# A change to a kernel

A Trainium2 kernel in Tile for eight cores. Each change is traced through the code before it is run; then its result is given, and at the end why.

## The inputs

From the reference program:

~~~python
D_MODEL = 1024
BATCH = 1
SEQ = 2048
DEPTH = 1
MEM_LEN = 256
HEAD_DIM = 64
CHUNK = 128
A_GROUPS = 4
A_WIDTH = D_MODEL // 2
A_GROUP_W = A_WIDTH // A_GROUPS
SWA_HEADS = 4
SWA_KV_HEADS = 2
SWA_WIDTH = SWA_HEADS * HEAD_DIM
SWA_KV_WIDTH = SWA_KV_HEADS * HEAD_DIM
WINDOW = 128
MEM_HEADS = 4
MEM_WIDTH = MEM_HEADS * HEAD_DIM
MIX_WIDTH = A_WIDTH + SWA_WIDTH + MEM_WIDTH
IN_WIDTH = 2 * A_WIDTH + SWA_WIDTH + 2 * SWA_KV_WIDTH + MEM_WIDTH + MIX_WIDTH
N_BUCKETS = 32
MAX_DISTANCE = 128
EPS = 1e-6
NEG = -1e30
kernel_name = "hymba_gmlp_swa_sink_memxattn_layer"
_drawn_inputs = setup_float32
def setup_float32(seed: int = 0) -> dict:
    key = jax.random.key(0)
    ks = jax.random.split(key, 16)
    f32 = jnp.float32
    x = jax.random.normal(ks[0], (BATCH, SEQ, D_MODEL), f32)
    mem = jax.random.normal(ks[1], (BATCH, MEM_LEN, D_MODEL), f32)
    pre_norm_g = 1.0 + 0.05 * jax.random.normal(ks[2], (DEPTH, D_MODEL), f32)
    post_norm_g = 1.0 + 0.05 * jax.random.normal(ks[3], (DEPTH, D_MODEL), f32)
    mem_norm_g = 1.0 + 0.05 * jax.random.normal(ks[4], (DEPTH, D_MODEL), f32)
    w_in = jax.random.normal(ks[5], (DEPTH, D_MODEL, IN_WIDTH), f32) * D_MODEL ** -0.5
    w_mem_kv = jax.random.normal(ks[6], (DEPTH, D_MODEL, 2 * MEM_WIDTH), f32) * D_MODEL ** -0.5
    v_norm_g = 1.0 + 0.05 * jax.random.normal(ks[7], (DEPTH, A_WIDTH), f32)
    v_norm_b = 0.02 * jax.random.normal(ks[8], (DEPTH, A_WIDTH), f32)
    w_spatial = jax.random.normal(ks[9], (DEPTH, A_GROUPS, CHUNK, CHUNK), f32) * CHUNK ** -0.5
    b_spatial = 1.0 + 0.1 * jax.random.normal(ks[10], (DEPTH, A_GROUPS, CHUNK), f32)
    attn_sinks = 0.5 * jax.random.normal(ks[11], (DEPTH, SWA_HEADS), f32)
    rel_bias = 0.5 * jax.random.normal(ks[12], (N_BUCKETS, SWA_HEADS), f32)
    w_out = jax.random.normal(ks[13], (DEPTH, MIX_WIDTH, D_MODEL), f32) * MIX_WIDTH ** -0.5
    return {"x": x, "mem": mem, "pre_norm_g": pre_norm_g, "post_norm_g": post_norm_g,
            "mem_norm_g": mem_norm_g, "w_in": w_in, "w_mem_kv": w_mem_kv,
            "v_norm_g": v_norm_g, "v_norm_b": v_norm_b, "w_spatial": w_spatial,
            "b_spatial": b_spatial, "attn_sinks": attn_sinks, "rel_bias": rel_bias,
            "w_out": w_out}
def setup_float32(seed=0):
    import zlib
    import numpy as np
    out = dict(_drawn_inputs(seed))
    spreads = {}
    factors = {'mem_norm_g': 8.0,
     'v_norm_g': 16.544,
     'v_norm_b': 42.891,
     'attn_sinks': 64.0,
     'b_spatial': 5.411,
     'rel_bias': 8.0}
    for name, (base, spread) in spreads.items():
        noise = np.random.default_rng([zlib.crc32(name.encode()), seed]).standard_normal(out[name].shape)
        drawn = base * np.exp(spread * noise) if base else spread * noise
        out[name] = __import__('jax').numpy.asarray(drawn.astype(out[name].dtype))
    for name, factor in factors.items():
        out[name] = (out[name] * factor).astype(out[name].dtype)
    return out
def setup_inputs():
    return {k: jnp.asarray(v).astype(jnp.bfloat16) for k, v in setup_float32(0).items()}
~~~

## The kernel

This version passes the check below.

~~~python
import numpy as np
import ml_dtypes
import concourse.bass as bass
import concourse.tile as tile
from concourse import mybir
from concourse.libnrt import PhysicalAddress
from concourse.replica_groups import logical_to_physical_core_id
from concourse.kernels.custom_comms.operand import get_peer_info
BF = mybir.dt.bfloat16
F32 = mybir.dt.float32
ACT = mybir.ActivationFunctionType
ALU = mybir.AluOpType
AX = mybir.AxisListType
EPS = 1e-6
NEG = -1e30
EIGHT = ("core_a", "core_b", "hbm")
GROUPS = [list(range(8))]
def input_shard_spec():
    return {
        "x": (None, EIGHT, None),
        "w_mem_kv": (None, None, EIGHT),
    }
def _bucket_table():
    i = np.arange(384)
    dist = 255 - i
    n = np.maximum(dist, 0)
    large = 16 + (np.log(np.maximum(n, 1) / 16) / np.log(128 / 16) * 16).astype(np.int32)
    large = np.minimum(large, 31)
    b = np.where(n < 16, n, large)
    valid = (dist >= 0) & (dist < 128)
    t = np.zeros((33, 384), np.float32)
    t[b, i] = valid
    t[32] = np.where(valid, 0.0, NEG)
    return t.astype(ml_dtypes.bfloat16)
def _const_pack():
    c = np.zeros((128, 384), np.float32)
    c[:, :128] = np.eye(128)
    c[:, 128:256] = 0.5 * np.triu(np.ones((128, 128)))
    c[:, 256:] = np.eye(128)[::-1]
    return c.astype(ml_dtypes.bfloat16)
def kernel(tc, ins, outs):
    nc = tc.nc
    out = outs[0]
    x, mem = ins["x"], ins["mem"]
    w_in, w_out, w_mkv = ins["w_in"], ins["w_out"], ins["w_mem_kv"]
    cpack_d = nc.inline_tensor(_const_pack(), "cpack")
    btab_d = nc.inline_tensor(_bucket_table(), "btab")
    flag_np = np.zeros((8, 128), np.float32)
    flag_np[0, :] = NEG
    flag_d = nc.inline_tensor(flag_np, "firstflag")
    e_d = nc.dram_tensor("bias_e", [4 * 384], BF)
    with (
        tc.sbuf_pool(name="sb", bufs=1) as sb,
        tc.sbuf_pool(name="wk", bufs=2) as wk,
        tc.psum_pool(name="ps", bufs=1) as ps,
    ):
        def bank(shape=(128, 512), dt=F32):
            return ps.tile(list(shape), dt, tag="bank", bufs=8, name="bank")
        KV = sb.tile([128, 3, 256], BF, name="KV")
        mkr = sb.tile([128, 8, 2, 64], BF, name="mkr")
        recv = sb.tile([128, 2, 8, 1024], BF, name="recv")
        obuf = sb.tile([128, 2, 1024], BF, name="obuf")
        with tc.collective(
            replica_groups=GROUPS,
            shared_outs=[KV[:, 0, :], mkr[:], recv[:]],
            sems=16,
        ) as cc, tc.manual_schedule():
            s_halo, s_mkv = cc.sems[0], cc.sems[1]
            s_out = [cc.sems[2:9], cc.sems[9:16]]
            small = sb.tile([128, 8], F32, name="small")
            nc.vector.memset(small[:], 1.0)
            warm = sb.tile([128, 512], BF, name="warm")
            nc.vector.memset(warm[:], 1.0)
            rel = sb.tile([33, 4], BF, name="rel")
            nc.vector.memset(rel[32:33, :], 1.0)
            mhalf = sb.tile([128, 8], F32, name="mhalf")
            nc.gpsimd.memset(mhalf[:], -0.5)
            halfs = sb.tile([1, 128], BF, name="halfs")
            nc.gpsimd.memset(halfs[:], 0.5)
            xt = sb.tile([128, 2, 1024], BF, name="xt")
            cpack = sb.tile([128, 384], BF, name="cpack_s")
            rows = sb.tile([16, 128], BF, name="rows")
            btab = sb.tile([33, 384], BF, name="btab_s")
            nc.sync.dma_start(xt[:, 0, :], x[0, 0:128, :])
            nc.scalar.dma_start(cpack[:], cpack_d[:])
            nc.sync.dma_start(xt[:, 1, :], x[0, 128:256, :])
            nc.scalar.activation(small[:], small[:], ACT.Ln)
            nc.scalar.activation(small[:], small[:], ACT.Exp)
            nc.sync.dma_start(rows[0:8, :], ins["pre_norm_g"][0, :].rearrange("(a b) -> a b", b=128))
            nc.sync.dma_start(rows[8:16, :], ins["mem_norm_g"][0, :].rearrange("(a b) -> a b", b=128))
            nc.sync.dma_start(rel[0:32, :], ins["rel_bias"][:, :])
            nc.sync.dma_start(btab[:], btab_d[:])
            ident = cpack[:, 0:128]
            tri = cpack[:, 128:256]
            flip = cpack[:, 256:384]
            wv = w_in[0].rearrange("(k p) c -> p k c", p=128)
            w_s = {}
            def load_w(name, c0, c1, gate=None):
                tl = sb.tile([128, 8, c1 - c0], BF, name="w_" + name)
                if gate is not None:
                    nc.vector.tensor_copy(tl[0:1, 0, 0:1], gate)
                nc.sync.dma_start(tl[:], wv[:, :, c0:c1])
                w_s[name] = tl
            load_w("kv", 1280, 1536)
            memt = sb.tile([128, 2, 1024], BF, name="memt")
            nc.sync.dma_start(memt[:], mem[0].rearrange("(t p) c -> p t c", p=128))
            wm = sb.tile([128, 8, 64], BF, name="wm")
            nc.sync.dma_start(wm[:], w_mkv[0].rearrange("(k p) c -> p k c", p=128))
            load_w("q", 1024, 1280)
            wp = bank()
            for i in range(8):
                nc.tensor.matmul(wp[:], warm[:, 0:128], warm[:], start=True, stop=True)
            ss = sb.tile([128, 8], F32, name="ss")
            rx = sb.tile([128, 4], F32, name="rx")
            junk = sb.tile([128, 512], BF, name="junk")
            junk2 = sb.tile([128, 512], BF, name="junk2")
            def squares(src, c):
                nc.scalar.activation(junk[:], src[:, 0:512], ACT.Square, accum_out=ss[:, 2 * c:2 * c + 1])
                nc.vector.tensor_tensor_reduce(junk2[:], src[:, 512:1024], src[:, 512:1024], 1.0, 1024 * EPS,
                                               ALU.mult, ALU.add, ss[:, 2 * c + 1:2 * c + 2])
            def rsqrt(o, a, b):
                nc.scalar.activation(o, a, ACT.Ln, bias=b)
                nc.scalar.activation(o, o, ACT.Exp, scale=-0.5)
            gcol = sb.tile([128, 16], F32, name="gcol")
            xT = sb.tile([128, 8, 256], BF, name="xT")
            diag = sb.tile([128, 2, 128], BF, name="diag")
            def xscale(t):
                nc.vector.tensor_scalar(diag[:, t], ident, rx[:, t:t + 1], 32.0, ALU.mult, ALU.mult)
                ps_ = [bank((128, 4, 128)) for _ in range(2)]
                for k in range(8):
                    nc.tensor.matmul(ps_[k // 4][:, k % 4, :], xt[:, t, k * 128:(k + 1) * 128], diag[:, t],
                                     start=True, stop=True)
                return ps_
            def xevac(t, ps_):
                ts = slice(t * 128, (t + 1) * 128)
                nc.vector.tensor_tensor(xT[:, 0:4, ts], ps_[0][:],
                                        gcol[:, 0:4].unsqueeze(2).to_broadcast([128, 4, 128]), ALU.mult)
                nc.vector.tensor_scalar(xT[:, 4, ts], ps_[1][:, 0, :], gcol[:, 4:5], None, ALU.mult)
                for k in range(5, 8):
                    nc.scalar.activation(xT[:, k, ts], ps_[1][:, k - 4, :], ACT.Copy, scale=gcol[:, k:k + 1])
            gcol_p = bank((128, 16), BF)
            ep = bank((4, 384))
            es = sb.tile([4, 384], BF, name="es")
            brev = sb.tile([128, 4, 256], BF, name="brev")
            squares(xt[:, 0, :], 0)
            rsqrt(rx[:, 0:1], ss[:, 0:1], ss[:, 1:2])
            nc.tensor.transpose(gcol_p[:], rows[:], ident[0:16, 0:16])
            nc.tensor.matmul(ep[:], rel[:], btab[:], start=True, stop=True)
            px0 = xscale(0)
            squares(xt[:, 1, :], 1)
            rsqrt(rx[:, 1:2], ss[:, 2:3], ss[:, 3:4])
            nc.vector.tensor_copy(gcol[:], gcol_p[:])
            nc.vector.tensor_copy(es[:], ep[:])
            px1 = xscale(1)
            nc.gpsimd.dma_start(e_d[:].rearrange("(h i) -> h i", h=4), es[:])
            xevac(0, px0)
            xevac(1, px1)
            nc.sync.dma_start(brev[:], bass.AP(e_d[:].tensor, 0, [[1, 128], [384, 4], [1, 256]]))
            load_w("v0", 512, 768)
            load_w("v1", 768, 1024)
            sink = sb.tile([128, 4], BF, name="sink")
            nc.sync.dma_start(sink[:], ins["attn_sinks"][0:1, :].to_broadcast([128, 4]))
            pid = nc.sync.partition_id()
            flag = sb.tile([128, 1], F32, name="flag")
            nc.sync.dma_start(flag[:], flag_d[bass.ds(pid, 1), :].rearrange("a p -> p a"))
            def projT(wt, nblk, c0=0):
                p = bank((128, nblk, 256))
                for b in range(nblk):
                    for k in range(8):
                        nc.tensor.matmul(p[:, b, :], wt[:, k, c0 + b * 128:c0 + (b + 1) * 128], xT[:, k, :],
                                         start=(k == 0), stop=(k == 7))
                return p
            pk = projT(w_s["kv"], 1)
            nc.vector.tensor_copy(KV[:, 1:3, 0:128], pk[:, 0, :].rearrange("p (t c) -> p t c", t=2))
            pv = bank((128, 2, 128))
            for t in range(2):
                for k in range(8):
                    nc.tensor.matmul(pv[:, t, :], xT[:, k, t * 128:(t + 1) * 128], w_s["kv"][:, k, 128:256],
                                     start=(k == 0), stop=(k == 7))
            pmt = []
            for t in range(2):
                p = bank((128, 8, 128), BF)
                for k in range(8):
                    nc.tensor.transpose(p[:, k, :], memt[:, t, k * 128:(k + 1) * 128], ident)
                pmt.append(p)
            wqp = sb.tile([128, 8, 256], BF, name="wqp")
            qT = sb.tile([128, 2, 256], BF, name="qT")
            wmg = sb.tile([128, 8, 64], BF, name="wmg")
            memT = sb.tile([128, 8, 256], BF, name="memT")
            mkv = sb.tile([128, 2, 64], BF, name="mkv")
            nc.gpsimd.tensor_tensor(wmg[:], wm[:], gcol[:, 8:16].unsqueeze(2).to_broadcast([128, 8, 64]), ALU.mult)
            squares(memt[:, 0, :], 2)
            squares(memt[:, 1, :], 3)
            nc.scalar.activation(KV[:, 1:3, 128:256], pv[:], ACT.Copy, scale=0.5)
            for b, eng in ((0, nc.vector), (1, nc.gpsimd)):
                eng.tensor_copy(wqp[:, :, b * 128:(b + 1) * 128].rearrange("p k (a d) -> p k a d", a=2),
                                w_s["q"][:].rearrange("p k (a b d) -> p b k a d", a=2, b=2)[:, b])
            for t in range(2):
                nc.vector.tensor_copy(memT[:, 0:4, t * 128:(t + 1) * 128], pmt[t][:, 0:4, :])
                nc.scalar.copy(memT[:, 4:8, t * 128:(t + 1) * 128], pmt[t][:, 4:8, :])
            for t in range(2):
                rsqrt(rx[:, 2 + t:3 + t], ss[:, 4 + 2 * t:5 + 2 * t], ss[:, 5 + 2 * t:6 + 2 * t])
            pq = projT(wqp, 2)
            p = bank((128, 2, 64))
            for t in range(2):
                for k in range(8):
                    nc.tensor.matmul(p[:, t, :], memT[:, k, t * 128:(t + 1) * 128], wmg[:, k, :],
                                     start=(k == 0), stop=(k == 7))
            nc.scalar.activation(qT[:], pq[:], ACT.Copy, scale=0.125)
            for t in range(2):
                nc.vector.tensor_scalar(mkv[:, t, :], p[:, t, :], rx[:, 2 + t:3 + t], 16.0, ALU.mult, ALU.mult)
            def phys(core):
                return PhysicalAddress.from_phys(logical_to_physical_core_id(core, 0))
            for arm in tc.SwitchCoreId([mybir.EngineType.Pool], n=128):
                r = arm.logical % 8
                base = arm.logical - r
                def send(dst, o, i, sem):
                    peer = get_peer_info(arm.pa, phys(base + dst))
                    cc.remote_dma(o, i, remote_sem=sem, pid=peer.peer_pid,
                                  routing_id=peer.peer_routing_id, dma_engine_mask=peer.peer_dma_mask)
                def incs(src):
                    return get_peer_info(phys(base + src), arm.pa).peer_dma_mask.bit_count()
                send((r + 1) % 8, KV[:, 0, :], KV[:, 2, :], s_halo)
                for d in range(1, 8):
                    send((r + d) % 8, mkr[:, r], mkv[:], s_mkv)
                nc.gpsimd.tensor_copy(mkr[:, r], mkv[:])
                cc.wait_inc(s_halo, incs((r + 7) % 8), acquire=[KV[:, 0, :]])
                cc.wait_inc(s_mkv, sum(incs((r + d) % 8) for d in range(1, 8)), acquire=[mkr[:]])
            load_w("u0", 0, 256, gate=mkv[0:1, 1, 0:1])
            load_w("u1", 256, 512)
            wsp = sb.tile([128, 4, 128], BF, name="wsp")
            nc.sync.dma_start(wsp[:], ins["w_spatial"][0].rearrange("g t s -> t g s"))
            vg_bc = sb.tile([128, 512], BF, name="vg_bc")
            nc.sync.dma_start(vg_bc[:], ins["v_norm_g"][0:1, :].to_broadcast([128, 512]))
            vb_bc = sb.tile([128, 512], BF, name="vb_bc")
            nc.sync.dma_start(vb_bc[:], ins["v_norm_b"][0:1, :].to_broadcast([128, 512]))
            bsp = sb.tile([1, 512], BF, name="bsp")
            nc.sync.dma_start(bsp[:], ins["b_spatial"][0:1].rearrange("a g t -> a (g t)"))
            load_w("mq", 1536, 1792)
            load_w("z0", 1792, 2304)
            load_w("z1", 2304, 2816)
            wo = sb.tile([128, 8, 1024], BF, name="wo")
            wov = w_out[0].rearrange("(k p) c -> p k c", p=128)
            for h in range(2):
                nc.sync.dma_start(wo[:, h * 4:h * 4 + 4, :], wov[:, h * 4:h * 4 + 4, :])
            pg32 = sb.tile([128, 1024], BF, name="pg32")
            nc.sync.dma_start(pg32[:], ins["post_norm_g"][0:1, :].to_broadcast([128, 1024]))
            mqT = sb.tile([128, 2, 256], BF, name="mqT")
            mkT = sb.tile([128, 2, 256], BF, name="mkT")
            bias = sb.tile([128, 2, 4, 256], BF, name="bias")
            sinkf = sb.tile([128, 4], F32, name="sinkf")
            oT = sb.tile([128, 4, 256], BF, name="oT")
            class Attn:
                def __init__(self, t, is_swa):
                    self.t, self.is_swa = t, is_swa
                    self.order = [0, 1, 2, 3] if is_swa else [0, 2, 1, 3]
                    n = ("s" if is_swa else "m") + str(t)
                    self.P = sb.tile([128, 4, 256], BF, name="P" + n)
                    self.st = sb.tile([128, 16], F32, name="st" + n)
                    self.r = sb.tile([128, 4], BF, name="r" + n)
                    self.PT = sb.tile([128, 4, 2, 128], BF, name="PT" + n)
                    if is_swa:
                        self.L = sb.tile([128, 4, 256], F32, name="L" + n)
                def scores(self):
                    ts = slice(self.t * 128, (self.t + 1) * 128)
                    self.S = [bank((128, 2, 256)) for _ in range(2)]
                    for b in range(2):
                        for a in range(2):
                            if self.is_swa:
                                nc.tensor.matmul(self.S[a][:, b, :], qT[64 * a:64 * a + 64, b, ts],
                                                 KV[64 * a:64 * a + 64, self.t:self.t + 2, 0:128], start=True, stop=True)
                            else:
                                nc.tensor.matmul(self.S[a][:, b, :], mqT[64 * a:64 * a + 64, b, ts],
                                                 mkT[64 * a:64 * a + 64, b, :], start=True, stop=True)
                def top(self):
                    st = self.st
                    if self.is_swa:
                        for i, h in enumerate(self.order):
                            nc.vector.tensor_tensor_reduce(self.L[:, i, :], self.S[i // 2][:, i % 2, :], bias[:, self.t, h, :],
                                                           1.0, sinkf[:, h:h + 1], ALU.add, ALU.max, st[:, 12 + i:13 + i])
                        nc.vector.tensor_scalar(st[:, 0:4], st[:, 12:16], -1.0, None, ALU.mult)
                        nc.vector.tensor_tensor(st[:, 8:12], sinkf[:], st[:, 0:4], ALU.add)
                    else:
                        for a in range(2):
                            nc.vector.tensor_reduce(st[:, 2 * a:2 * a + 2], self.S[a][:], AX.X, ALU.max, negate=True)
                def exps(self):
                    st = self.st
                    for i in range(4):
                        src = self.L[:, i, :] if self.is_swa else self.S[i // 2][:, i % 2, :]
                        nc.scalar.activation(self.P[:, i, :], src, ACT.Exp, bias=st[:, i:i + 1],
                                             accum_out=st[:, 4 + i:5 + i])
                    if self.is_swa:
                        nc.scalar.activation(st[:, 8:12], st[:, 8:12], ACT.Exp)
                def norm(self):
                    st = self.st
                    if self.is_swa:
                        nc.vector.tensor_tensor(st[:, 4:8], st[:, 4:8], st[:, 8:12], ALU.add)
                    with nc.allow_low_precision("the probabilities are bf16"):
                        nc.vector.reciprocal(self.r[:], st[:, 4:8])
                    nc.vector.tensor_tensor(self.P[:], self.P[:], self.r[:].unsqueeze(2).to_broadcast([128, 4, 256]), ALU.mult)
                def trans(self):
                    pt = bank((128, 4, 2, 128), BF)
                    for i in range(4):
                        for j in range(2):
                            nc.tensor.transpose(pt[:, i, j, :], self.P[:, i, j * 128:(j + 1) * 128], ident)
                    nc.vector.tensor_copy(self.PT[:, 0:2], pt[:, 0:2])
                    nc.scalar.copy(self.PT[:, 2:4], pt[:, 2:4])
                def values(self):
                    t = self.t
                    o = bank((128, 2, 128))
                    for h in range(4):
                        i = self.order.index(h)
                        for j in range(2):
                            if self.is_swa:
                                vsrc = KV[:, t + j, 128 + (h // 2) * 64:192 + (h // 2) * 64]
                            else:
                                vsrc = mkr[:, 4 + h, j, :]
                            nc.tensor.matmul(o[64 * (h % 2):64 * (h % 2) + 64, h // 2, :], vsrc, self.PT[:, i, j, :],
                                             start=(j == 0), stop=(j == 1))
                    blk = 0 if self.is_swa else 2
                    nc.scalar.copy(oT[:, blk:blk + 2, t * 128:(t + 1) * 128], o[:])
            vn = sb.tile([128, 2, 4, 128], BF, name="vn")
            gv = sb.tile([128, 2, 4, 128], BF, name="gv")
            lst = sb.tile([128, 2, 4, 6], F32, name="lst")
            lmv = sb.tile([128, 2, 4, 2], F32, name="lmv")
            lrs = sb.tile([128, 2, 4], F32, name="lrs")
            def av_half(p, t, h):
                for k in range(8):
                    nc.tensor.matmul(p[:, h * 256:(h + 1) * 256], xT[:, k, t * 128:(t + 1) * 128],
                                     w_s["v%d" % h][:, k, :], start=(k == 0), stop=(k == 7))
            def ln_stats(t):
                for g in range(4):
                    nc.vector.bn_stats(lst[:, t, g, :], gv[:, t, g, :])
                for g in range(4):
                    nc.vector.bn_aggr(lmv[:, t, g, :], lst[:, t, g, :])
                nc.vector.tensor_scalar(lrs[:, t], lmv[:, t, :, 1], EPS, None, ALU.add)
                nc.gpsimd.tensor_tensor(lrs[:, t], lrs[:, t], mhalf[:, 0:4], ALU.pow)
            def ln_apply(t):
                for g in range(4):
                    nc.vector.tensor_scalar(vn[:, t, g, :], gv[:, t, g, :], lmv[:, t, g, 0:1], lrs[:, t, g:g + 1],
                                            ALU.subtract, ALU.mult)
                vf = vn[:, t].rearrange("p g c -> p (g c)")
                nc.gpsimd.tensor_tensor(vf, vf, vg_bc[:], ALU.mult)
                nc.gpsimd.tensor_tensor(vf, vf, vb_bc[:], ALU.add)
            s1, s0 = Attn(1, True), Attn(0, True)
            m1, m0 = Attn(1, False), Attn(0, False)
            bp = [bank((128, 2, 256)) for _ in range(2)]
            for hh in range(2):
                nc.tensor.matmul(bp[hh][:], flip, brev[:, 2 * hh:2 * hh + 2, :], start=True, stop=True)
            nc.vector.tensor_copy(bias[:, 1, 0:2], bp[0][:])
            nc.scalar.copy(bias[:, 1, 2:4], bp[1][:])
            for hh in range(2):
                nc.scalar.activation(bias[:, 0, 2 * hh:2 * hh + 2, 0:128], bp[hh][:, :, 0:128], ACT.Identity,
                                     bias=flag[:, 0:1])
            nc.gpsimd.tensor_copy(sinkf[:], sink[:])
            nc.gpsimd.tensor_copy(bias[:, 0, :, 128:256], bias[:, 1, :, 128:256])
            s1.scores()
            s0.scores()
            s1.top()
            s1.exps()
            s0.top()
            s0.exps()
            pav = [bank(), bank()]
            for h in range(2):
                for t in range(2):
                    av_half(pav[t], t, h)
            for t in range(2):
                nc.scalar.activation(gv[:, t], pav[t][:].rearrange("p (g c) -> p g c", g=4), ACT.Gelu_apprx_tanh)
            s1.norm()
            s0.norm()
            mk2 = sb.tile([128, 2, 4, 64], BF, name="mk2")
            nc.vector.tensor_copy(mk2[:].rearrange("p t r c -> p r t c"), mkr[:, 0:4])
            ln_stats(0)
            uT = sb.tile([128, 4, 256], BF, name="uT")
            p = projT(w_s["u0"], 2)
            nc.scalar.activation(uT[:, 0:2, :], p[:], ACT.Gelu_apprx_tanh)
            s1.trans()
            p = projT(w_s["u1"], 2)
            nc.scalar.activation(uT[:, 2:4, :], p[:], ACT.Gelu_apprx_tanh)
            s0.trans()
            s1.values()
            pm = bank((128, 2, 256), BF)
            for a in range(2):
                for t in range(2):
                    nc.tensor.transpose(pm[:, a, t * 128:(t + 1) * 128], mk2[:, t, 2 * a:2 * a + 2, :], ident)
            nc.vector.tensor_copy(mkT[:], pm[:])
            ln_stats(1)
            ln_apply(0)
            p = projT(w_s["mq"], 2)
            nc.vector.tensor_scalar(mqT[:], p[:], 0.25, None, ALU.mult)
            s0.values()
            m0.scores()
            m0.top()
            m0.exps()
            m1.scores()
            ln_apply(1)
            wspT = sb.tile([128, 4, 128], BF, name="wspT")
            p = bank((128, 4, 128), BF)
            for g in range(4):
                nc.tensor.transpose(p[:, g, :], wsp[:, g, :], ident)
            nc.vector.tensor_tensor(wspT[:], p[:], tri.unsqueeze(1).to_broadcast([128, 4, 128]), ALU.mult)
            yT = sb.tile([128, 8, 256], BF, name="yT")
            th = sb.tile([128, 2, 2, 4, 128], F32, name="th")
            sz = sb.tile([128, 2, 2, 4, 128], BF, name="sz")
            def z_mm(t, half):
                ts = slice(t * 128, (t + 1) * 128)
                p = bank((128, 4, 128))
                for b in range(4):
                    for k in range(8):
                        nc.tensor.matmul(p[:, b, :], w_s["z%d" % half][:, k, b * 128:(b + 1) * 128], xT[:, k, ts],
                                         start=(k == 0), stop=(k == 7))
                return p
            def z_act(t, half, p):
                nc.scalar.activation(th[:, t, half], p[:], ACT.Tanh, scale=0.5)
                nc.vector.scalar_tensor_tensor(sz[:, t, half], th[:, t, half], 1.0, p[:], ALU.add, ALU.mult)
            def sv_mm(t):
                sv = bank((128, 4, 128))
                nc.tensor.matmul(sv[:], halfs[:], bsp[:], start=True, stop=False)
                for g in range(4):
                    nc.tensor.matmul(sv[:, g, :], vn[:, t, g, :], wspT[:, g, :], start=False, stop=(g == 3))
                return sv
            def y_a(t, sv):
                ts = slice(t * 128, (t + 1) * 128)
                nc.vector.tensor_tensor(sz[:, t, 0], uT[:, :, ts], sz[:, t, 0], ALU.mult)
                nc.vector.tensor_tensor(yT[:, 0:4, ts], sv[:], sz[:, t, 0], ALU.mult)
            def y_bc(t):
                ts = slice(t * 128, (t + 1) * 128)
                nc.vector.tensor_tensor(yT[:, 4:8, ts], sz[:, t, 1], oT[:, :, ts], ALU.mult)
            so = sb.tile([128, 2, 2], F32, name="so")
            rp = sb.tile([128, 2], F32, name="rp")
            def out_mm(t, po, kk):
                for h in range(2):
                    for k in range(4 * kk, 4 * kk + 4):
                        nc.tensor.matmul(po[h][:], yT[:, k, t * 128:(t + 1) * 128],
                                         wo[:, k, h * 512:(h + 1) * 512], start=(k == 0), stop=(k == 7))
            tmp = sb.tile([128, 512], BF, name="tmp")
            def post(t, po, last):
                nc.scalar.activation(junk[:], po[0][:], ACT.Square, accum_out=so[:, t, 0:1])
                nc.vector.tensor_scalar(so[:, t, 0:1], so[:, t, 0:1], 1024 * EPS, None, ALU.add)
                nc.scalar.activation(junk[:], po[1][:], ACT.Square, accum_out=so[:, t, 1:2])
                r = rp[:, t:t + 1]
                if last:
                    rsqrt(r, so[:, t, 1:2], so[:, t, 0:1])
                else:
                    nc.vector.tensor_tensor(r, so[:, t, 0:1], so[:, t, 1:2], ALU.add)
                    nc.gpsimd.tensor_tensor(r, r, mhalf[:, 0:1], ALU.pow)
                nc.scalar.activation(tmp[:], po[1][:], ACT.Copy, scale=r)
                nc.vector.scalar_tensor_tensor(obuf[:, t, 0:512], po[0][:], r, pg32[:, 0:512], ALU.mult, ALU.mult)
                nc.vector.tensor_tensor(tmp[:], tmp[:], pg32[:, 512:1024], ALU.mult)
                nc.vector.tensor_tensor(obuf[:, t, 0:512], obuf[:, t, 0:512], xt[:, t, 0:512], ALU.add)
                nc.vector.tensor_tensor(obuf[:, t, 512:1024], tmp[:], xt[:, t, 512:1024], ALU.add)
            def ship(t):
                for arm in tc.SwitchCoreId([mybir.EngineType.Pool], n=128):
                    r = arm.logical % 8
                    base = arm.logical - r
                    if r == 0:
                        for q in range(1, 8):
                            n = get_peer_info(phys(base + q), arm.pa).peer_dma_mask.bit_count()
                            cc.wait_inc(s_out[t][q - 1], n, acquire=[recv[:, t, q, :]])
                    else:
                        peer = get_peer_info(arm.pa, phys(base))
                        cc.remote_dma(recv[:, t, r, :], obuf[:, t, :], remote_sem=s_out[t][r - 1], pid=peer.peer_pid,
                                      routing_id=peer.peer_routing_id, dma_engine_mask=peer.peer_dma_mask)
                first = pid == 0
                nc.sync.dma_start(out[0, t * 128:(t + 1) * 128, :], obuf[:, t, :], cond=first)
                for q in (2, 4, 1, 6, 5, 3, 7):
                    nc.sync.dma_start(out[0, q * 256 + t * 128:q * 256 + (t + 1) * 128, :], recv[:, t, q, :], cond=first)
            z00 = z_mm(0, 0)
            z_act(0, 0, z00)
            m0.norm()
            sv0 = sv_mm(0)
            y_a(0, sv0)
            z01 = z_mm(0, 1)
            m1.top()
            z_act(0, 1, z01)
            m1.exps()
            nc.gpsimd.tensor_scalar(pg32[:], pg32[:], 32.0, None, ALU.mult)
            m0.trans()
            po0 = [bank(), bank()]
            out_mm(0, po0, 0)
            m0.values()
            y_bc(0)
            m1.norm()
            m1.trans()
            out_mm(0, po0, 1)
            post(0, po0, False)
            ship(0)
            z10 = z_mm(1, 0)
            m1.values()
            sv1 = sv_mm(1)
            z_act(1, 0, z10)
            y_a(1, sv1)
            z11 = z_mm(1, 1)
            z_act(1, 1, z11)
            y_bc(1)
            po1 = [bank(), bank()]
            out_mm(1, po1, 0)
            out_mm(1, po1, 1)
            post(1, po1, True)
            ship(1)
~~~

## The check

Each version is built for the chip and then run in the instruction-level simulator with its race detector on. The run must end, and the outputs must be finite and agree with the reference within bounds. A version can fail by a data race, a semaphore race, a deadlock, NaN or inf, wrong values, a read of memory that it has not written, or a refusal by the build. The simulator fills memory that was never written with NaN and refuses most reads of bytes that still belong to an earlier tile. Tile gives a tile its slot at its first write; tiles of one tag take their slots in the order in which the code first writes them, while other ready work may be reordered; a deadlock over slots is found when the kernel is built.

## Change 1, to the kernel above

~~~diff
--- before.py
+++ after.py
@@ -84,7 +84,6 @@
             nc.sync.dma_start(xt[:, 0, :], x[0, 0:128, :])
             nc.scalar.dma_start(cpack[:], cpack_d[:])
             nc.sync.dma_start(xt[:, 1, :], x[0, 128:256, :])
-            nc.scalar.activation(small[:], small[:], ACT.Ln)
             nc.scalar.activation(small[:], small[:], ACT.Exp)
             nc.sync.dma_start(rows[0:8, :], ins["pre_norm_g"][0, :].rearrange("(a b) -> a b", b=128))
             nc.sync.dma_start(rows[8:16, :], ins["mem_norm_g"][0, :].rearrange("(a b) -> a b", b=128))
@@ -119,8 +118,7 @@
                 nc.vector.tensor_tensor_reduce(junk2[:], src[:, 512:1024], src[:, 512:1024], 1.0, 1024 * EPS,
                                                ALU.mult, ALU.add, ss[:, 2 * c + 1:2 * c + 2])
             def rsqrt(o, a, b):
-                nc.scalar.activation(o, a, ACT.Ln, bias=b)
-                nc.scalar.activation(o, o, ACT.Exp, scale=-0.5)
+                nc.gpsimd.scalar_tensor_tensor(o, a, b, mhalf[:, 0:1], ALU.add, ALU.pow)
             gcol = sb.tile([128, 16], F32, name="gcol")
             xT = sb.tile([128, 8, 256], BF, name="xT")
             diag = sb.tile([128, 2, 128], BF, name="diag")
@@ -257,7 +255,6 @@
                     n = ("s" if is_swa else "m") + str(t)
                     self.P = sb.tile([128, 4, 256], BF, name="P" + n)
                     self.st = sb.tile([128, 16], F32, name="st" + n)
-                    self.r = sb.tile([128, 4], BF, name="r" + n)
                     self.PT = sb.tile([128, 4, 2, 128], BF, name="PT" + n)
                     if is_swa:
                         self.L = sb.tile([128, 4, 256], F32, name="L" + n)
@@ -295,9 +292,9 @@
                     st = self.st
                     if self.is_swa:
                         nc.vector.tensor_tensor(st[:, 4:8], st[:, 4:8], st[:, 8:12], ALU.add)
-                    with nc.allow_low_precision("the probabilities are bf16"):
-                        nc.vector.reciprocal(self.r[:], st[:, 4:8])
-                    nc.vector.tensor_tensor(self.P[:], self.P[:], self.r[:].unsqueeze(2).to_broadcast([128, 4, 256]), ALU.mult)
+                    nc.vector.reciprocal(st[:, 4:8], st[:, 4:8])
+                    for i in range(4):
+                        nc.vector.tensor_scalar(self.P[:, i, :], self.P[:, i, :], st[:, 4 + i:5 + i], None, ALU.mult)
                 def trans(self):
                     pt = bank((128, 4, 2, 128), BF)
                     for i in range(4):
@@ -434,16 +431,12 @@
                         nc.tensor.matmul(po[h][:], yT[:, k, t * 128:(t + 1) * 128],
                                          wo[:, k, h * 512:(h + 1) * 512], start=(k == 0), stop=(k == 7))
             tmp = sb.tile([128, 512], BF, name="tmp")
-            def post(t, po, last):
+            def post(t, po):
                 nc.scalar.activation(junk[:], po[0][:], ACT.Square, accum_out=so[:, t, 0:1])
                 nc.vector.tensor_scalar(so[:, t, 0:1], so[:, t, 0:1], 1024 * EPS, None, ALU.add)
                 nc.scalar.activation(junk[:], po[1][:], ACT.Square, accum_out=so[:, t, 1:2])
                 r = rp[:, t:t + 1]
-                if last:
-                    rsqrt(r, so[:, t, 1:2], so[:, t, 0:1])
-                else:
-                    nc.vector.tensor_tensor(r, so[:, t, 0:1], so[:, t, 1:2], ALU.add)
-                    nc.gpsimd.tensor_tensor(r, r, mhalf[:, 0:1], ALU.pow)
+                rsqrt(r, so[:, t, 1:2], so[:, t, 0:1])
                 nc.scalar.activation(tmp[:], po[1][:], ACT.Copy, scale=r)
                 nc.vector.scalar_tensor_tensor(obuf[:, t, 0:512], po[0][:], r, pg32[:, 0:512], ALU.mult, ALU.mult)
                 nc.vector.tensor_tensor(tmp[:], tmp[:], pg32[:, 512:1024], ALU.mult)
@@ -483,7 +476,7 @@
             m1.norm()
             m1.trans()
             out_mm(0, po0, 1)
-            post(0, po0, False)
+            post(0, po0)
             ship(0)
             z10 = z_mm(1, 0)
             m1.values()
@@ -496,5 +489,5 @@
             po1 = [bank(), bank()]
             out_mm(1, po1, 0)
             out_mm(1, po1, 1)
-            post(1, po1, True)
+            post(1, po1)
             ship(1)
~~~

### Trace

1. The diff in order.
 - Hunk 1 drops the `ACT.Ln` on `small`; the `ACT.Exp` on `small` stays.
 - Hunk 2 replaces the two ScalarE lines of `rsqrt` with one `nc.gpsimd.scalar_tensor_tensor(o, a, b, mhalf[:, 0:1], ALU.add, ALU.pow)`; touches `rx`, `ss`, `rp`, `so`, `mhalf`, all SBUF F32.
 - Hunk 3 drops the tile `self.r` ([128,4] BF, four instances).
 - Hunk 4 makes `norm` take the reciprocal in place in `st[:, 4:8]` and scale `P` by four `tensor_scalar` calls.
 - Hunk 5 drops `last` from `post`, so both calls go through `rsqrt`.
 - Hunks 6 and 7 adapt the two calls of `post`.
 - No semaphore of `cc.sems` is named by any hunk.

2. Hunk 1. `nc.vector.memset(small[:], 1.0)` still writes all of `small` before `nc.scalar.activation(small[:], small[:], ACT.Exp)` reads it. The result was exp(ln 1) = 1 and is now e, finite. Does anyone read `small` afterwards? No printed line does. Without the warm Ln, are activation tables still right? The Trainium skill's page "ScalarE: Activation LUTs" says a back-end pass puts a load before each activation that needs one. Closed.

3. Hunk 2, arithmetic. The operand order is in0 = `a`, scalar = `b`, in1 = `mhalf[:, 0:1]`, so the result is (a + b) pow -0.5. The kernel uses the same order in `scalar_tensor_tensor(sz[:, t, half], th[:, t, half], 1.0, p[:], ALU.add, ALU.mult)`, which has to mean (th + 1)·p for silu. For c = 0: `a = ss[:, 0:1]` is the sum of squares of columns 0 to 511; `b = ss[:, 1:2]` is the sum of the rest, started at 1024·EPS. The old form was exp(-0.5·ln(a + b)), the same number. With x near unit variance, a + b is near 1024, and the power gives 1/32; `xscale` multiplies by 32.0. The base is positive through the 1024·EPS term, so no NaN from pow.

4. Hunk 2, legality. Can GpSimd take these operands? All of `ss`, `rx`, `so`, `rp` and `mhalf` come from `sb.tile`, not from a PSUM bank, so the ban on PSUM for GpSimd is not met. All are F32 [128,1]. ALU.pow already runs on GpSimd in `nc.gpsimd.tensor_tensor(lrs[:, t], lrs[:, t], mhalf[:, 0:4], ALU.pow)`, and ALU.add in `ln_apply`. A GpSimd instruction with a scalar operand already stands in `nc.gpsimd.tensor_scalar(pg32[:], ...)`, though with an immediate. The three-operand form on GpSimd with a [128,1] scalar is new, and the Trainium skill does not say whether that form is taken there. No printed line forbids it; this remains the main uncertainty.

5. Hunk 2, first writer of the bytes. `nc.gpsimd.memset(mhalf[:], -0.5)` fills all 128 rows and 8 columns before the first `rsqrt`. It is also a Pool instruction: could another core's share be stale? The page "GPSIMD Engine Reference" warns only where an instruction reads partitions another core wrote. Here partition p is written and read by the core owning p, and Tile generates dependencies besides. `ss[:, 0:1]` is written by the ScalarE `accum_out` and `ss[:, 1:2]` by the VectorE reduce; both are cross-engine dependencies that Tile sees from the operands. Columns go 2c and 2c+1 for c = 0..3, eight columns of an [128,8] tile; the memory calls use `ss[:, 4:5]`, `ss[:, 5:6]` and then `ss[:, 6:7]`, `ss[:, 7:8]`. In bounds and written.

6. Does moving work onto Pool make a cycle under `tc.manual_schedule()`? Taking queues in code order, Pool now runs: two memsets, rx0, rx1, the `e_d` DMA, `wmg`, the `wqp` copy for b = 1, rx2, rx3, the switch with the sends.
 - rx0 needs ScalarE square 0 and VectorE reduce 0, both earlier than any use of rx0.
 - VectorE then runs diag0 (needs rx0), reduce 1, the copies to `gcol` and `es`, diag1 (needs rx1). rx1 needs reduce 1, which stands before diag1. No cycle.
 - The `e_d` DMA needs `es`, copied before diag1; nothing that `es` needs waits on the DMA.
 - rx2 needs `squares(memt[:, 0, :], 2)`, which VectorE and ScalarE reach before `mkv`. Pool's `wmg` ahead of it needs `gcol` and `wm`; the `wqp` copy needs only the loaded `q` weights.
 - VectorE's `mkv` lines need rx2 and rx3, both before the Pool switch that sends `mkv`. Clean.

7. Across the eight cores. The halo and memory waits stand after rx2 and rx3 on Pool, after each core's own sends in the same arm. No core's send needs a receive from step 6's new instructions: KV[:, 2, :] and `mkv` are local. So the semaphore counts at `s_halo` and `s_mkv` are as before.

8. Hunk 5. In `post(0, po0)` the sum was a VectorE add and a Pool pow; it is one Pool instruction now. `so[:, t, 0:1]` is square-summed by ScalarE, then VectorE adds 1024·EPS to it; `so[:, t, 1:2]` is the other ScalarE sum. `rsqrt(r, so1, so0)` gives (so1 + so0 + 1024·EPS)^-0.5, and `pg32` carries the factor 32. Same value.

9. `post(1, po1)` used ScalarE; it now puts its pow on Pool behind `ship(0)`. On core 0 Pool sits in `cc.wait_inc(s_out[0][q - 1], n, ...)` for q = 1..7 before reaching it. Could core 0 hold up those senders? Core q reaches `ship(0)` after `post(0)` and its arm is only `cc.remote_dma(...)`, with no `cc.wait_inc`. Its earlier waits were on the halo and the memory blocks, which core 0 issued in the first switch, before `ship(0)`. So all seven increments arrive, Pool goes on, and rp[:, 1:2] is computed. In `ship(1)` core q sends `obuf[:, 1, :]` into `recv[:, 1, q, :]` with s_out[1]: separate semaphores `cc.sems[9:16]`. The cost is time on core 0 only. ScalarE and VectorE wait for `r` on core 0, but nothing that the other cores need comes from them. No cycle.

10. Are other Pool instructions that `post(1)` needs behind a wait? `ln_stats(1)`, `ln_apply(1)` and the `pg32` scaling all stand before `ship(0)`, so VectorE's `vn`-dependent work for t = 1 is not blocked. Fine.

11. Hunks 3 and 4. `self.r` has no reader left: only `norm` used it. `st[:, 4 + i]` is written by `accum_out=st[:, 4 + i:5 + i]` for i = 0..3, and for the window heads the VectorE add of `st[:, 8:12]` follows. The reciprocal is in place, F32 to F32, same access pattern, so no partial overlap between halves; and the low-precision context is no longer needed because the output is not bf16.

12. The loop: i = 0 scales `P[:, 0, :]` by `st[:, 4:5]`; i = 1 by `st[:, 5:6]`; i = 3 by `st[:, 7:8]`. The old broadcast paired r[:, i] with P[:, i, :]: the same pairing, with `order` touching only later indexing. Is the scalar read too early? The page "VectorE: DVE Perf Modes" warns that a [P,1] statistic used as the next instruction's scalar can be stale without a semaphore. Reciprocal to tensor_scalar is exactly that adjacency, but both go through tracked tiles, where Tile places the waits; `ln_apply` relies on the same kind of scalar. Each write of `P` is in place with identical patterns, and `trans` reads `P` afterwards. Values are finite: an exp at the row maximum contributes to the memory sums, and the window sum includes the sink against a shared maximum, so neither reciprocal is of zero. Rounding improves, as the factor is no longer cut to bf16.

13. Weighing. Arithmetic is preserved everywhere, no queue cycle appears, no unwritten byte is read and SBUF use shrinks. The riskiest new access is the `scalar_tensor_tensor` on GpSimd; `nc.gpsimd.memset(mhalf[:], -0.5)` covers its third operand, and SBUF placement of all operands covers the memory rule. What remains is a possible refusal of that form on this engine, for which no line speaks. The forecast is that the version passes, with a build refusal as the next possibility.

Verdict before the run: it passes the check (chance of passing: 88 in 100).

### Result

The version was refused by the build.

~~~text
ValueError: I-164: Engine Pool is invalid for TensorScalarPtr instruction. Must be DVE. A scalar_tensor_tensor runs only on the Vector engine (DVE), and the compiler refuses the program. Use nc.vector.scalar_tensor_tensor
~~~

## Trying a fix

Steps 4 and 13 named this form as the open risk. I-164 says Pool is invalid for TensorScalarPtr and must be DVE; the line is `nc.gpsimd.scalar_tensor_tensor` in `rsqrt`. The repair must supply sum and power without ScalarE: a VectorE add and Pool pow, both forms used before the change.

~~~diff
--- before.py
+++ after.py
@@ -119,5 +119,6 @@
                                                ALU.mult, ALU.add, ss[:, 2 * c + 1:2 * c + 2])
             def rsqrt(o, a, b):
-                nc.gpsimd.scalar_tensor_tensor(o, a, b, mhalf[:, 0:1], ALU.add, ALU.pow)
+                nc.vector.tensor_tensor(o, a, b, ALU.add)
+                nc.gpsimd.tensor_tensor(o, o, mhalf[:, 0:1], ALU.pow)
             gcol = sb.tile([128, 16], F32, name="gcol")
             xT = sb.tile([128, 8, 256], BF, name="xT")
~~~

Both instructions are forms that `post(0, po0, False)` used before the change, on [128,1] F32 tiles in SBUF, so the engine refusal goes. The VectorE adds follow their own reduces and need only earlier ScalarE squares; the Pool powers need only those adds, so no cycle arises. No tile or semaphore is added. The remaining risk is a second fault hidden behind the refusal, such as in the four-call scaling in `norm`, whose forms look ordinary. Chance of passing: 93 in 100.

The patched version passed the check.

The run confirms that the build takes this pair and that the outputs hold; the patched version was not run on a chip. The patch cures the fault. It gives up the single-instruction form and puts the sum on VectorE, where before the change only `post(0, po0, False)` had it; the power stays off ScalarE. The rest of the change passed only together with it. The forecast's powers "need only those adds" is false: they also read `mhalf`, filled by a Pool memset. In `post` its "own reduces" is a `tensor_scalar`.

## Why change 1 failed

The rule that decides comes from the message: a `scalar_tensor_tensor` runs only on the Vector engine, whatever its operands are and wherever they lie. Before the change the kernel kept to it: that form stood only on `nc.vector`, and where Pool took a power it was in a `tensor_tensor`, for `lrs` and for `r` in `post`.

On a chip. The build refuses this version, so no program exists and nothing reaches a chip.

The trace in hindsight. Step 4 went wrong. It found that the three-operand form on GpSimd was new, then let it stand with "No printed line forbids it". It leaned on ALU.pow in a `tensor_tensor` and on an immediate-scalar `tensor_scalar`; neither shows that another instruction is accepted by the engine. In the kernel before the change, the add before Pool's power in `post` is a separate Vector instruction. That split pointed at the limit without proving it.

Step 13 ranked the refusal as the next possibility but gave it too little weight.

Step 7 counts the halo and memory waits as standing "after rx2 and rx3 on Pool", and step 9 says that Pool "sits in" `cc.wait_inc` on core 0. Both are false: by default `cc.wait_inc` itself executes nothing and holds no engine; later accesses to the acquired buffers wait. The cost in time on core 0 that step 9 derives from that hold falls away with it. Step 9 also has core 0 issue the halo and the memory blocks that core q waits for. That is false too: core q's halo comes from core (q + 7) % 8, which is core 0 only for q = 1, and its memory blocks come from all seven other cores. Those sends need no data from another core, so the conclusion that no cycle arises does not suffer. Step 12 says that `order` touches only later indexing; that is false as well, since `top` already walks `self.order` for the window heads. There it is 0, 1, 2, 3, so the pairing in `norm` is unaffected.

To carry over. When a change moves an operation to another engine, check that the exact instruction form is allowed on that engine: the same ALU operation in a `tensor_tensor` on GpSimd does not license a `scalar_tensor_tensor` there.
